# A change to a kernel

A Trainium2 kernel in raw Bass. Each change is traced through the code before it is run; then its result is given, and at the end why.

## The inputs

From the reference program:

~~~python
D_MODEL = 1024
BATCH = 1
SEQ = 512
DEPTH = 2
DEC_BATCH = 1
DEC_SEQ = 32
PAST_LEN = 256
CHUNK = 64
Q_BLOCK = 128
H_A = 4
D_A = D_MODEL // 16
DV_A = 2 * D_A
ATT_WIDTH = H_A * DV_A
H_M = 4
D_M = D_MODEL // 16
ML_WIDTH = H_M * D_M
CONV_CH = D_MODEL // 4
CONV_K = 3
MIX_WIDTH = ATT_WIDTH + ML_WIDTH + CONV_CH
H_X = 4
D_X = D_MODEL // H_X
N_MEM = 256
D_FF = -(-8 * D_MODEL // (3 * 256)) * 256
NUM_BUCKETS = 32
MAX_DISTANCE = 128
EPS = 1e-6
IN_WIDTHS = (H_A * 2 * D_A, H_A * 2 * D_A, H_A * DV_A, ML_WIDTH, ML_WIDTH, ML_WIDTH, ML_WIDTH, H_M, H_M, CONV_CH, CONV_CH, CONV_CH)
IN_COLS = sum(IN_WIDTHS)
kernel_name = 'hybrid_streaming_encoder_step'
~~~

The reference program's inputs, by name, type and shape:

~~~text
x_prompt: float32 [1, 512, 1024]
x_sample: float32 [1, 32, 1024]
mem_prompt: float32 [1, 256, 1024]
cache_att_k: float32 [2, 1, 256, 4, 128]
cache_att_v: float32 [2, 1, 256, 4, 128]
cache_mem_k: float32 [2, 1, 256, 4, 256]
cache_mem_v: float32 [2, 1, 256, 4, 256]
state_mlstm_C: float32 [2, 1, 4, 64, 64]
state_mlstm_n: float32 [2, 1, 4, 64]
state_mlstm_m: float32 [2, 1, 4]
state_conv: float32 [2, 1, 2, 256]
norm_mix: float32 [2, 1024]
w_in: float32 [2, 1024, 3336]
mlstm_gate_bias: float32 [2, 2, 4]
conv_w: float32 [2, 3, 256]
lambda_params: float32 [2, 4, 64]
norm_att_heads: float32 [2, 512]
norm_mlstm_heads: float32 [2, 256]
w_out: float32 [2, 1024, 1024]
norm_cross: float32 [2, 1024]
w_cq: float32 [2, 1024, 1024]
w_ck: float32 [2, 1024, 1024]
w_cv: float32 [2, 1024, 1024]
w_co: float32 [2, 1024, 1024]
norm_ffn: float32 [2, 1024]
w_gate: float32 [2, 1024, 2816]
w_up: float32 [2, 1024, 2816]
w_down: float32 [2, 2816, 1024]
rel_bias: float32 [32, 4]
norm_final: float32 [1024]
~~~

## The kernel

This version passes the check below. Parts that the changes do not touch are left out, as marked.

~~~python
import math
from contextlib import ExitStack
import concourse.bass as bass
import numpy as np
from concourse import mybir
F32 = mybir.dt.float32
F32R = mybir.dt.float32r
I32 = mybir.dt.int32
ALU = mybir.AluOpType
ACT = mybir.ActivationFunctionType
AX = mybir.AxisListType
P = 128
D = 1024
KT = D // P
SEQ, DEC, PAST, N_MEM = 512, 32, 256, 256
DEPTH = 2
T = SEQ + DEC
HALF = T // 2
HALVES = ((0, HALF), (HALF, T))
H_A, D_A, DV_A = 4, 64, 128
H_M, D_M, L_M = 4, 64, 64
NC_M = SEQ // L_M + 1
TM = NC_M * L_M
HC = H_M * NC_M
H_X, D_X = 4, 256
D_FF = 2816
FT = D_FF // P
HID = 8
N_FF = -(-FT // HID)
DOWN = [f"down{f}" for f in range(N_FF)]
EPS = 1e-6
MASKED = -1e30
NQ = SEQ // P
OFF = {}
# ... lines 35 to 39 left out
ML_FILL = [("qa", 1), ("ka", 1)]
ATT_FILL = [("va", 1), ("ck", 0), ("qa", 2), ("ka", 2), ("va", 2), ("qa", 3), ("ka", 3), ("va", 3),
            ("ck", 1), ("cv", 0), ("ck", 2), ("ck", 3), ("cv", 1)]
TAIL_FILL = [("ck", 4), ("ck", 5)]
CROSS_FILL = [[("cq", 2), ("cq", 3), ("cv", 2)], [("cq", 4), ("cq", 5), ("ck", 6), ("ck", 7)],
              [("cq", 6), ("cq", 7), ("cv", 3)]]
FINISHED = (4, 5, 0, 1, 2, 3)
KORD = (0, 1, 4, 5, 6, 7, 2, 3)
C_ID, C_BLK, C_MASK, C_SEL, C_CHUNK = 0, 128, 256, 320, 576
C_ALL = 585
N_IN, U_ST, LAM_C, GB, M_IN, N_PAR = 36, 38, 42, 44, 46, 50
RAW, LA = 3, 1
NHL = LA + 2
# ... lines 53 to 66 left out
def lay_bias(rel_bias):
    rel = np.arange(SEQ)[None, :] - np.arange(P)[:, None] - (SEQ - P)
    n = np.abs(rel)
    f = np.float32
    large = 8 + (np.log(np.maximum(n, 1).astype(f) / f(8)) / f(math.log(128 / 8)) * f(8)).astype(np.int32)
    bucket = np.where(rel > 0, 16, 0) + np.where(n < 8, n, np.minimum(large, 15))
    out = np.ascontiguousarray(rel_bias[bucket].transpose(0, 2, 1))
    out[0:64, :, SEQ - 64:SEQ] = MASKED
    return out
def build_layer(l, units, tiles, early):
# ... lines 77 to 80 left out
        if kind in ("ml", "gates", "o", "b", "c", "h", "qa", "ka", "va"):
            name, jj = (("mq", "mk", "mv")[j // 2], j % 2) if kind == "ml" else (kind, j)
            parts, m = [("w_in", 0, KT, OFF[name] + P * jj, 0)], P
        elif kind in DOWN:
# ... lines 85 to 103 left out
        for n, (before, behind) in enumerate(phases):
# ... lines 105 to 123 left out
    for n, ((kind, j), step) in enumerate(zip([("ml", n) for n in range(6)] + [("o", 0), ("o", 1)], rows)):
# ... lines 125 to 136 left out
    jobs = [(h, i) for h in range(H_A) for i in range(NQ + 1)]
    phases = []
    finish = {0: [("f_square", 4)], 1: [("f_sum", 4)], 2: [("f_scale", 4), ("f_square", 5)], 3: [("f_sum", 5)], 4: [("f_scale", 5)]}
    for n in range(len(jobs) + 3):
        ph, behind = [], []
        if 1 <= n <= len(jobs):
            ph.append(("a_soft", jobs[n - 1]))
        if n < len(jobs):
            ph.append(("a_score", jobs[n]))
        if n >= 3:
            ph.append(("a_mix", jobs[n - 3]))
            if jobs[n - 3][1] == NQ:
                ph.append(("f_square", jobs[n - 3][0]))
                finish[n] = [("f_sum", jobs[n - 3][0])]
                finish[n + 1] = [("f_scale", jobs[n - 3][0])]
        if 2 <= n < len(jobs) + 2:
            ph.append(("a_prob", jobs[n - 2]))
        if n < len(jobs):
            ph.append(("a_exp", jobs[n]))
        behind += finish.get(n, []) if n < len(jobs) + 2 else []
        if n < len(jobs) and jobs[n][1] == NQ and jobs[n][0] + 1 < H_A:
            behind.append(("a_turn", jobs[n][0] + 1))
        phases.append((ph, behind))
    late = KORD[:-1]
    for n, k in enumerate(late):
        ph = phases[(NQ + 1) * (H_A - 1) + n][0]
        ph.insert([i for i, step in enumerate(ph + [("a_exp", 0)]) if step[0] == "a_exp"][0], ("f_split", k))
    weave(phases[:-1], ATT_FILL)
    steps.extend(phases[-1][0])
    weave([([], []) for _ in TAIL_FILL], TAIL_FILL)
    o0, o1 = tile("out", 0), tile("out", 1)
    steps.extend([("f_sum", H_A - 1), o0[0], ("f_scale", H_A - 1), o0[1], ("f_split", KORD[-1]), o1[0], o0[2], o1[1],
                  ("stat", ("out", 0))])
    def residual(kind, m0=0):
        for m in range(m0, KT):
            steps.extend(tile(kind, m))
            if m and kind not in DOWN[:-1]:
                steps.append(("stat", (kind, m - 1)))
        if kind not in DOWN[:-1]:
            steps.append(("stat", (kind, KT - 1)))
# ... lines 177 to 179 left out
    jobs = [(h, i) for h in range(H_X) for i in range(NQ + 1)]
# ... lines 181 to 204 left out
    g0 = tile("gate", 0)
    steps.extend([g0[0], ("norm_sum", 2), g0[1], ("norm", 2), g0[2]])
    for f in range(N_FF):
        for m in range(f * HID, min(FT, (f + 1) * HID)):
            if m:
                steps.extend(tile("gate", m))
            steps.extend(tile("up", m))
        residual(DOWN[f])
    if l == DEPTH - 1:
        steps.extend([("norm_sum", 3), ("norm", 3)] + [("y", k) for k in range(KT)])
    return steps
def banks_of(kind, j):
    banks = {"norm_sum": (2,), "norm": (2, 3),
             "rows_last": (1,), "rows_carry": (2,), "rows_turn": (0,),
             "ml_score": (0, 1, 2, 3), "ml_turn": (0, 1, 2, 3), "ml_state": (0, 2), "ml_out": (1, 3),
             "a_turn": (0, 2), "a_score": (0, 1), "a_prob": (2,), "a_mix": (3,),
             "f_sum": (2,), "f_scale": (2, 3), "x_prob": (2,), "x_mix": (2, 3)}
    if kind == "x_score":
        return (job(j) % 2,)
    return banks.get(kind, ())
def job(j):
    return (NQ + 1) * j[0] + j[1]
class Plan:
    def __init__(self):
        self.units, self.tiles, self.early = [], [], set()
        self.steps = [build_layer(l, self.units, self.tiles, self.early) for l in range(DEPTH)]
        self.layer_units = [1 + max(u for m, _, _, u in self.tiles if m == l) for l in range(DEPTH)]
        self.tile_of = {(l, k, j): (n, u) for n, (l, k, j, u) in enumerate(self.tiles)}
        self.slot_freed, freed = [], [0, 0]
        for n, (_, kind, _, _) in enumerate(self.tiles):
            freed[n % 2] += 1 if kind == "ck" else 2
# ... lines 236 to 244 left out
PLAN = Plan()
SUMS = [[step for step in steps if step[0] in ("norm_sum", "f_sum")] for steps in PLAN.steps]
OUTS = [("y_fm", (P, KT, T)), ("k_fm", (DEPTH, H_A, P, T)), ("mk_fm", (DEPTH, P, KT, N_MEM)),
# ... lines 248 to 253 left out
EVEN_ODD = ((0, D_M), (D_M, P))
def ml_blocks(b):
    return [(b, c) for c in range(NC_M - 1)] if b < 2 else [(0, NC_M - 1), (1, NC_M - 1)]
def att_shape(i):
    return (P, P * i, P * (i + 1)) if i < NQ else (DEC, SEQ, PAST + DEC)
def hybrid_streaming_encoder_step(nc, dram, out):
    ctx = ExitStack()
    with ctx:
        ctx.enter_context(nc.allow_non_contiguous_dma(reason="a few short rows of parameters and states"))
        def sb(name, shape, dt=F32):
            return ctx.enter_context(nc.sbuf_tensor(name, shape, dt))
        def sem(name):
            return ctx.enter_context(nc.semaphore(name))
# ... lines 267 to 282 left out
        ident = const[:, C_ID:C_ID + P]
# ... lines 284 to 305 left out
        def region(name, shape, dt=F32, at=None):
            words = int(np.prod(shape[1:]))
            if at is None:
                at = top[0]
                top[0] += (words + 7) // 8 * 8
            assert at + words <= size, (name, at + words, size)
            return nc.alloc_sbuf_tensor_at(name, shape, dt, offset=base + 4 * at)
# ... lines 313 to 329 left out
        kh = region("kh", [P, 2, T])
        vh = region("vh", [P, T])
        at_vtok = top[0]
        vtok_a = region("vtok_a", [P, 2, NQ + 1, P])
# ... lines 334 to 375 left out
        def bank(name):
            return ctx.enter_context(nc.psum_tensor(name, [P, 512], F32))
        proj = [[bank(f"proj{s}{h}") for h in range(2)] for s in range(2)]
        wk = [bank(f"work{b}") for b in range(4)]
# ... lines 380 to 383 left out
        full = [sem(f"full{b}") for b in range(4)]
        free = [sem(f"free{b}") for b in range(4)]
# ... lines 386 to 390 left out
        class Signals:
            def __init__(self, l):
                def s(name):
                    return sem(f"{name}_{l}")
                self.loads_in, self.rows_spread, self.root_ready = s("loads_in"), s("rows_spread"), s("root_ready")
                self.xn_hi_s, self.xn_lo_s = s("xn_hi_s"), s("xn_lo_s")
                self.xg_hi_s, self.xg_lo_s = s("xg_hi_s"), s("xg_lo_s")
                self.sq_ready, self.sq_added, self.head_sq = s("sq_ready"), s("sq_added"), s("head_sq")
                self.pads_set, self.o_sig, self.biased = s("pads_set"), s("o_sig"), s("biased")
                self.ls_in, self.ls_out = s("ls_in"), s("ls_out")
                self.scan_done, self.carry_done = s("scan_done"), s("carry_done")
                self.gate_in, self.gate_exp = s("gate_in"), s("gate_exp")
                self.diag_done, self.conv_done = s("diag_done"), s("conv_done")
                self.lam_sums, self.lam_exp = s("lam_sums"), s("lam_exp")
                self.ml_exp, self.ml_h = s("ml_exp"), s("ml_h")
                self.past_in = [s("past_in0"), s("past_in1")]
                self.a_neg, self.a_exp, self.a_ready = s("a_neg"), s("a_exp"), s("a_ready")
                self.xmem_in = [s("xmem_in0"), s("xmem_in1")]
                self.x_negd, self.x_ready, self.xo_hi_s = s("x_negd"), s("x_ready"), s("xo_hi_s")
                self.hid_in, self.g_act_s, self.hid_hi_s, self.hid_lo_s = s("hid_in"), s("g_act_s"), s("hid_hi_s"), s("hid_lo_s")
                self.k_stored, self.mk_stored, self.mv_stored = s("k_stored"), s("mk_stored"), s("mv_stored")
                self.v_stored = [s("v_stored0"), s("v_stored1")]
                self.m_stored, self.stored = s("m_stored"), s("stored")
        signals = [Signals(l) for l in range(DEPTH)]
        units, tiles = PLAN.units, PLAN.tiles
        def mixers_stored(e, l):
            e.wait_ge(signals[l].stored, 16 * 8)
            e.wait_ge(signals[l].k_stored, 16 * H_A)
            for r in range(2):
                e.wait_ge(signals[l].v_stored[r], 32 * (H_A // 2))
        def head_tile(k):
            return att_o[:, k, :] if k < H_A else mq[:, k - H_A, 0:T] if k < 6 else oc[:, k - 6, :]
        def next_operand(name, l):
            g = {"out": par[:, l, 8:16], "co": par[:, l, 16:24], DOWN[-1]: par[:, l, 0:8]}[name]
            return (g, xn_hi, xn_lo) if name == DOWN[-1] else (g, xg_hi, xg_lo)
        def stat_at(j):
            return KT * ("out", "co", DOWN[-1]).index(j[0]) + j[1]
        def memory_stored(e, l):
            e.wait_ge(signals[l].mk_stored, 16 * H_X)
            e.wait_ge(signals[l].mv_stored, 16)
        def wide(w):
            return w.rearrange("p k c -> p (k c)").rearrange("p (k c) -> p k c", c=2 * P)
        def token_sums(pe, bank, x, columns):
            n = columns.shape[-1]
            for t in range(NQ):
                nc.tensor.matmul(bank[:, n * t:n * t + n], x[:, P * t:P * t + P], columns, start=True, stop=True)
            return nc.tensor.matmul(bank[0:DEC, n * NQ:n * NQ + n], x[:, SEQ:T], columns, start=True, stop=True)
        def inverse_root(v, settle, n):
            x, w, r = ms[:, 0:n], ms_work[:, 0:n], root[:, 0:n]
            settle(v.tensor_scalar(r.bitcast(I32), x.bitcast(I32), -0.5, float(0x5F3759DF), ALU.mult, ALU.add))
            for step in range(3):
                settle(v.tensor_tensor(w, x, r, ALU.mult))
                settle(v.scalar_tensor_tensor(out=w, in0=w, scalar=-0.5, in1=r, op0=ALU.mult, op1=ALU.mult))
                last = v.scalar_tensor_tensor(out=r, in0=w, scalar=1.5, in1=r, op0=ALU.add, op1=ALU.mult)
                if step < 2:
                    settle(last)
            return last
        def tile_full(e, l, kind, j):
            e.wait_ge(unit_done, PLAN.tile_of[l, kind, j][1] + 1)
        def tile_read(e, l, kind, j):
            n = PLAN.tile_of[l, kind, j][0]
            e.wait_ge(slot_free[n % 2], PLAN.slot_freed[n])
        def bank_full(e, l, kind, j, b):
            e.wait_ge(full[b], PLAN.fills[l, kind, j, b])
        def bank_read(e, l, kind, j, b):
            e.wait_ge(free[b], PLAN.fills[l, kind, j, b])
        def banks_free(e, l, kind, j, banks=None):
            for b in banks_of(kind, j) if banks is None else banks:
                if PLAN.filled_before[l, kind, j][b]:
                    e.wait_ge(free[b], PLAN.filled_before[l, kind, j][b])
        with nc.Block() as block:
            @block.sync
            def _(sp):
                def load(dst, src, s):
                    sp.dma_start(dst, src).then_inc(s, 16)
                load(g_first[:], dram["g_first"], p_g)
                load(xT[:, 0:2, :], dram["x"][:, 0:2, :], p_x[0])
# ... lines 468 to 476 left out
                for l in range(DEPTH):
                    S = signals[l]
                    def weights(n):
                        if n < len(units):
                            if n >= RAW:
                                sp.wait_ge(split_lo, n - RAW + 1)
                            load(raw[:, n % RAW], dram["weights"][n].rearrange("p (k c) -> p k c", c=P), raw_in[n % RAW])
                    def to(name):
                        return out[name][l:l + 1]
                    def load_past(h):
                        r = h % 2
                        load(past_kT[:, r], dram["past_kT"][l, h], S.past_in[r])
                        load(past_v[:, r], dram["past_v"][l, h], S.past_in[r])
                    def load_memory(h):
                        r = h % 2
                        load(xkT[:, r], dram["mem_kT"][l, h], S.xmem_in[r])
                        load(xv[:, r], dram["mem_v"][l, h], S.xmem_in[r])
                    for kind, j in PLAN.steps[l]:
                        if kind == "loads":
                            if l:
                                sp.wait_ge(unit_done, PLAN.layer_units[l - 1])
                            load(lam_in[:], dram["lam_in"][l], S.loads_in)
                            load(c_in[:], dram["state_C"][l], S.loads_in)
                            load_past(0)
                            load_past(1)
                        elif kind == "unit":
# ... lines 503 to 511 left out
                            if u["kind"] == "out" and u["j"] == 0:
                                sp.wait_ge(S.xn_lo_s, KT)
                                mixers_stored(sp, l)
                                load_memory(0)
                                load_memory(1)
                            if u["kind"] == "gates":
                                sp.wait_ge(S.biased, 1)
                                for q in range(2):
                                    for h in range(H_M):
                                        load(rows[h * NC_M:(h + 1) * NC_M, q, :],
                                             gst[h:h + 1, q, :].rearrange("o (c t) -> o c t", c=NC_M), S.rows_spread)
                            if u["kind"] == "b" and u["j"] == 1:
                                sp.wait_ge(S.conv_done, 2)
                                for k in range(2):
                                    load(to("p_conv").rearrange("l b j (k p) -> p (l b j) k", p=P)[:, :, k], u_out[:, k, 0, :], S.stored)
# ... lines 527 to 533 left out
                                tile_read(sp, l, "cv", H_X - 1)
                                tile_read(sp, l, "cv", H_X - 2)
                                load(to("p_mem_v").rearrange("l b (t p) h d -> p (l b t) (h d)", p=P), mv[:], S.mv_stored)
                        elif kind == "rows_turn":
                            sp.wait_ge(S.carry_done, 1)
                            load(to("p_mlstm_m").rearrange("l b h -> l (b h)"), rown[:, 120:124], S.m_stored)
                            load(to("s_mlstm_m").rearrange("l b h -> l (b h)"), rown[:, 124:128], S.m_stored)
                        elif kind == "ml_out" and j == 2:
                            for b in (0, 2):
                                bank_read(sp, l, "ml_state", 2, b)
                            for n, name in ((0, "p"), (2, "s")):
                                load(to(name + "_mlstm_C").rearrange("l b (hp two) d v -> (two d) (l b hp) v", two=2), c_fin[:, n:n + 2, :], S.stored)
                                load(to(name + "_mlstm_n").rearrange("l b (hp two) d -> (two d) (l b hp)", two=2), n_fin[:, n:n + 2], S.stored)
                        elif kind == "a_turn":
                            h, r = j, j % 2
                            for b in (0, 2):
                                bank_read(sp, l, "a_turn", h, b)
                            load(out["p_att_v"][l, h], vtok_a[:, r, 0:NQ, :], S.v_stored[r])
                            load(out["s_att_v"][l, h], vtok_a[0:DEC, r, NQ, :], S.v_stored[r])
                            tile_read(sp, l, "ka", h)
                            load(out["k_fm"][l, h], kh[:, r, :], S.k_stored)
                        elif kind == "a_mix" and j[1] == NQ:
                            if j[0] + 2 < H_A:
                                bank_full(sp, l, kind, j, 3)
                                load_past(j[0] + 2)
                        elif kind == "x_mix" and j[1] == 1 and j[0] + 2 < H_X:
                            bank_full(sp, l, kind, j, 3)
                            bank_full(sp, l, kind, j, 2)
                            load_memory(j[0] + 2)
                        elif kind == "y":
                            sp.wait_ge(y_done, j + 1)
                            load(out["y_fm"][:, j, :], y[:, j, :], e_out)
                for S in signals:
                    sp.wait_ge(S.stored, 16 * 8)
                    sp.wait_ge(S.m_stored, 32)
                    sp.wait_ge(S.k_stored, 16 * H_A)
                    sp.wait_ge(S.mk_stored, 16 * H_X)
                    sp.wait_ge(S.mv_stored, 16)
                    for r in range(2):
                        sp.wait_ge(S.v_stored[r], 32 * (H_A // 2))
                sp.wait_ge(e_out, 16 * KT)
            @block.tensor
            def _(pe):
                mm, tp = nc.tensor.matmul, nc.tensor.transpose
                for l in range(DEPTH):
                    S = signals[l]
                    def operand(u, k):
                        kind, kk = u["kind"], u["k0"] + k
                        if kind in ("ck", "cv"):
                            return mem_hi[:, kk, :], mem_lo[:, kk, :]
                        if kind == "co":
                            if u["j"] == 0:
                                bank_read(pe, l, "x_mix", (kk // 2, kk % 2), 2)
                                bank_read(pe, l, "x_mix", (kk // 2, kk % 2), 3)
                            return xn_hi[:, kk, :], xn_lo[:, kk, :]
# ... lines 589 to 596 left out
                        if kind == "gates":
                            if l:
                                pe.wait_ge(signals[l - 1].xg_lo_s, 2 * KT + kk + 1)
                            else:
                                pe.wait_ge(p_xl, kk + 1)
# ... lines 602 to 606 left out
                        kind, t = u["kind"], u["tile"]
# ... lines 608 to 637 left out
                    for kind, j in PLAN.steps[l]:
# ... lines 639 to 642 left out
                        elif kind == "norm_sum":
                            if j:
                                pe.wait_ge(S.sq_added, (KT - 1) * j)
                            elif l:
                                pe.wait_ge(signals[l - 1].sq_added, (KT - 1) * 3)
                            else:
                                pe.wait_ge(p_set, 1)
                                pe.wait_ge(p_add, KT - 1)
                            token_sums(pe, wk[2], ssum, ones[:, 0:1]).then_inc(full[2], 1)
                        elif kind in ("norm", "f_scale"):
                            if (l, kind, j) == (0, "norm", 0):
# ... lines 654 to 670 left out
                        elif kind == "rows_last":
                            pe.wait_ge(S.scan_done, 1)
                            mm(wk[1][0:1, 0:HC], rows[:, 3, 63:64], ident[0:HC, 0:HC], start=True, stop=True)
                            mm(wk[1][0:1, 64:64 + HC], rows[:, 6, 63:64], ident[0:HC, 0:HC], start=True, stop=True).then_inc(full[1], 1)
                        elif kind == "rows_carry":
                            pe.wait_ge(S.carry_done, 1)
                            mm(wk[2][0:HC, 0:1], rown[0:1, 0:HC], one_t[0:1, 0:1], start=True, stop=True).then_inc(full[2], 1)
                        elif kind == "rows_turn":
                            pe.wait_ge(S.gate_exp, 3)
                            tp(wk[0][0:L_M, 0:HC], rows[:, 4, :], ident[0:HC, 0:HC])
                            tp(wk[0][0:L_M, 64:64 + HC], rows[:, 11, :], ident[0:HC, 0:HC]).then_inc(full[0], 1)
                        elif kind == "ml_score":
                            blocks = ml_blocks(j)
                            w = L_M * len(blocks)
                            pe.wait_ge(S.diag_done, 3)
                            def spread(bank, q, more):
                                if j < 2:
                                    return mm(bank[:, 0:w], const[0:HC, C_SEL + P * j:C_SEL + P * j + P],
                                              diag[:, q, 0:8, :], start=True, stop=not more)
                                for n in range(2):
                                    last = mm(bank[:, L_M * n:L_M * n + L_M], const[0:HC, C_SEL + P * n:C_SEL + P * n + P],
                                              diag[:, q, 8, :], start=True, stop=not more)
                                    if more:
                                        last = mm(bank[:, L_M * n:L_M * n + L_M], ident, const[:, C_MASK:C_MASK + L_M],
                                                  start=False, stop=True)
                                return last
# ... lines 697 to 701 left out
                            if j < 2:
                                last = mm(wk[0][:, 0:w].rearrange("p (c t) -> p c t", t=L_M), ident,
                                          const[:, None, C_MASK:C_MASK + L_M].broadcast_to([P, 8, L_M]), start=False, stop=True)
                            last.then_inc(full[0], 1)
                            spread(wk[3], 1, False).then_inc(full[3], 1)
                            for n, (hp, c) in enumerate(blocks):
                                cc = slice(L_M * c, L_M * c + L_M)
                                for a, b in EVEN_ODD:
                                    last = mm(wk[1][a:b, L_M * n:L_M * n + L_M], mk[a:b, hp, cc], mq[a:b, hp, cc], start=True, stop=True)
                            last.then_inc(full[1], 1)
                            spread(wk[2], 2, False).then_inc(full[2], 1)
                        elif kind == "ml_turn":
                            blocks = ml_blocks(j)
                            per = len(blocks) // 2
                            for src, b0 in ((mvv, 0), (mk, 2)):
                                for n, (hp, c) in enumerate(blocks):
# ... lines 718 to 721 left out
                                    if n % per == per - 1:
                                        last.then_inc(full[b0 + n // per], 1)
                        elif kind == "ml_state":
                            blocks = ml_blocks(j)
                            for b in range(4):
                                bank_read(pe, l, "ml_turn", j, b)
                            for n in range(len(blocks)):
                                for a, b in EVEN_ODD:
                                    last = mm(wk[0][a:b, L_M * n:L_M * n + L_M], k_ml[a:b, n, :], v_ml[a:b, n, :], start=True, stop=True)
                            last.then_inc(full[0], 1)
                            for n in range(len(blocks)):
                                for a, b in EVEN_ODD:
                                    last = mm(wk[2][a:b, n:n + 1], k_ml[a:b, n, :], ones[a:b, 0:1], start=True, stop=True)
                            last.then_inc(full[2], 1)
                        elif kind == "ml_out":
                            blocks = ml_blocks(j)
# ... lines 738 to 742 left out
                            for what, bk in (("den", 3), ("num", 1)):
                                for n, (hp, c) in enumerate(blocks):
                                    cc = slice(L_M * n, L_M * n + L_M)
                                    for a, b in EVEN_ODD:
                                        if j < 2:
                                            state = None if c == 0 else (c_ml[a:b, c - 1, :], n_ml[a:b, c - 1:c])
                                        else:
                                            state = (c_in[a:b, n, :], par[a:b, l, N_IN + n:N_IN + n + 1])
                                        lhs = v_ml[a:b, n, :] if what == "num" else ones[a:b, 0:L_M]
                                        last = mm(wk[bk][a:b, cc], lhs, s_ml[a:b, n, :], start=True, stop=state is None)
                                        if state:
                                            lhs = state[0] if what == "num" else state[1].broadcast_to([D_M, D_M])
                                            last = mm(wk[bk][a:b, cc], lhs, q_ml[a:b, n, :], start=False, stop=True)
                                last.then_inc(full[bk], 1)
                        elif kind == "a_turn":
                            h, r = j, j % 2
                            tile_read(pe, l, "va", h)
                            tile_read(pe, l, "ka", h)
                            tile_read(pe, l, "qa", h)
                            banks_free(pe, l, kind, j, [0])
                            for t in range(NQ):
                                last = tp(wk[0][:, P * t:P * t + P], vh[:, P * t:P * t + P], ident)
                            last.then_inc(full[0], 1)
                            banks_free(pe, l, kind, j, [2])
                            tp(wk[2][0:DEC, 0:P], vh[:, SEQ:T], ident).then_inc(full[2], 1)
                        elif kind == "a_score":
                            (h, i), r = j, j[0] % 2
                            m, q0, nk = att_shape(i)
                            if i == NQ:
                                pe.wait_ge(S.past_in[r], 32 * (h // 2 + 1))
                            for c in range(2):
                                a, b = D_A * c, D_A * c + D_A
                                q = qh[a:b, r, q0:q0 + m]
                                if i < NQ:
                                    last = mm(wk[c][0:m, 0:nk], q, kh[a:b, r, 0:nk], start=True, stop=True)
                                else:
                                    mm(wk[c][0:m, 0:PAST], q, past_kT[a:b, r, :], start=True, stop=True)
                                    last = mm(wk[c][0:m, PAST:nk], q, kh[a:b, r, SEQ:T], start=True, stop=True)
                                last.then_inc(full[c], 1)
                        elif kind == "a_prob":
                            (h, i) = j
                            m, q0, nk = att_shape(i)
                            pe.wait_ge(S.a_ready, job(j) + 1)
                            for t in range((nk + P - 1) // P):
                                kk = min(P, nk - P * t)
                                last = tp(wk[2][0:kk, m * t:m * t + m], s_a[0:m, job(j) % 3, 0, P * t:P * t + kk], ident[0:m, 0:m])
                            last.then_inc(full[2], 1)
                        elif kind == "a_mix":
                            (h, i), r = j, j[0] % 2
                            m, q0, nk = att_shape(i)
                            bank_read(pe, l, "a_prob", j, 2)
                            bank_read(pe, l, "a_turn", h, 0)
                            bank_read(pe, l, "a_turn", h, 2)
                            nt = (nk + P - 1) // P
                            for t in range(nt):
                                kk = min(P, nk - P * t)
                                v = vtok_a[:, r, t, :] if i < NQ else past_v[:, r, t, :] if t < 2 else vtok_a[0:DEC, r, NQ, :]
                                last = mm(wk[3][:, 0:m], v, aT[0:kk, job(j) % 2, m * t:m * t + m], start=(t == 0), stop=(t == nt - 1))
                            last.then_inc(full[3], 1)
                        elif kind == "f_sum":
                            pe.wait_ge(S.head_sq, FINISHED.index(j) + 1)
                            token_sums(pe, wk[2], sq[:, 0, :], ones[:, 0:1] if j < H_A else const[:, C_BLK:C_BLK + P:D_M]).then_inc(full[2], 1)
                        elif kind == "x_score":
                            (h, i), r = j, j[0] % 2
                            m, q0, _ = att_shape(i)
                            tile_read(pe, l, "cq", 2 * h)
                            tile_read(pe, l, "cq", 2 * h + 1)
                            if i == NQ:
                                pe.wait_ge(S.xmem_in[r], 32 * (h // 2 + 1))
                            for d in range(2):
                                last = mm(wk[job(j) % 2][0:m, 0:N_MEM], qc[:, r, d, q0:q0 + m],
                                          mkT[:, 2 * h + d, :] if i < NQ else xkT[:, r, d, :], start=(d == 0), stop=(d == 1))
                            last.then_inc(full[job(j) % 2], 1)
                        elif kind == "x_prob":
                            (h, i) = j
                            m = att_shape(i)[0]
                            pe.wait_ge(S.x_ready, job(j) + 1)
                            for t in range(2):
                                last = tp(wk[2][:, m * t:m * t + m], xp[0:m, job(j) % 3, P * t:P * t + P], ident[0:m, 0:m])
                            last.then_inc(full[2], 1)
                        elif kind == "x_mix":
                            (h, d), r = j, j[0] % 2
# ... lines 825 to 827 left out
                            for t in range(2):
                                last = mm(wk[3][:, 0:SEQ], mv[:, t, c:c + P], pT[:, r, t, 0:SEQ], start=(t == 0), stop=(t == 1))
                            last.then_inc(full[3], 1)
                            banks_free(pe, l, kind, j, [2])
                            for t in range(2):
                                last = mm(wk[2][:, 0:DEC], xv[:, r, t, P * d:P * d + P], pT[:, r, t, SEQ:T], start=(t == 0), stop=(t == 1))
                            last.then_inc(full[2], 1)
            @block.scalar
            def _(act):
# ... lines 837 to 849 left out
                for l in range(DEPTH):
                    S = signals[l]
                    def settle(ins):
                        own[0] += 1
                        ins.then_inc(own_act, 1)
                        act.wait_ge(own_act, own[0])
                    def split(n):
                        if n < len(units):
                            act.wait_ge(raw_in[n % RAW], 16 * (n // RAW + 1))
                            if n >= NHL:
                                act.wait_ge(unit_done, n - NHL + 1)
                            u = units[n]
                            nt = u["nk"] * u["m"] // P
                            af(w_hi[:, n % NHL, 0:nt, :], raw[:, n % RAW, 0:nt, :], ACT.Copy).then_inc(split_hi, 1)
# ... lines 864 to 887 left out
                    for kind, j in PLAN.steps[l]:
# ... lines 889 to 995 left out
                        elif kind == "x_exp":
# ... lines 997 to 1002 left out
                            af(xp[0:m, r, :], wk[n % 2][0:m, 0:N_MEM], ACT.Exp, bias=x_neg[0:m, r:r + 1], scale=D_X ** -0.5,
                               accum_out=x_sum[0:m, r:r + 1]).then_inc(free[n % 2], 1)
                        elif kind == "x_prob":
                            (h, i) = j
                            m, q0, _ = att_shape(i)
                            bank_full(act, l, kind, j, 2)
                            if h >= 2:
                                bank_full(act, l, "x_mix", (h - 2, 1), 2)
                            af(pT[:, h % 2, :, q0:q0 + m], wk[2][:, 0:2 * m].rearrange("p (t m) -> p t m", t=2), ACT.Copy).then_inc(free[2], 1)
                        elif kind == "x_mix":
                            k = 2 * j[0] + j[1]
# ... lines 1014 to 1020 left out
            def _(dve):
# ... lines 1022 to 1037 left out
                for l in range(DEPTH):
                    S = signals[l]
                    def settle(ins):
                        own[0] += 1
                        ins.then_inc(own_dve, 1)
                        dve.wait_ge(own_dve, own[0])
                    def split(n):
                        if n < len(units):
                            dve.wait_ge(split_hi, n + 1)
                            u, r, s = units[n], n % RAW, n % NHL
                            nt = u["nk"] * u["m"] // P
                            v.tensor_tensor(w_lo[:, s, 0:nt, :], raw[:, r, 0:nt, :],
                                            w_hi[:, s, 0:nt, :].bitcast(F32), ALU.subtract).then_inc(split_lo, 1)
                    def evacuate(n):
# ... lines 1052 to 1055 left out
                        def scaled(dst, by=1.0, rows=slice(0, P)):
                            for h, (a, b) in enumerate(HALVES):
                                src = proj[s][h][rows, 0:HALF]
                                if by == 1.0:
                                    last = v.tensor_tensor(dst[:, a:b], src, rstd[rows, a:b], ALU.mult)
                                else:
                                    last = v.scalar_tensor_tensor(out=dst[:, a:b], in0=src, scalar=by, in1=rstd[rows, a:b],
                                                                  op0=ALU.mult, op1=ALU.mult)
                                last.then_inc(slot_free[s], 1)
                            return last
# ... lines 1066 to 1075 left out
                        elif kind == "ml":
                            scaled((mq, mk, mvv)[j // 2][:, j % 2, :], D_M ** -0.5 if j // 2 == 1 else 1.0)
                        elif kind == "o":
                            scaled(mo[:, j, :])
                        elif kind == "c":
                            scaled(cbuf)
                            tile_read(dve, l, kind, j)
                            settle(v.tensor_tensor(cbuf[:], cbuf[:], rstd[:], ALU.mult))
                        elif kind in ("qa", "ka"):
                            if j >= 2:
                                bank_full(dve, l, "a_score", (j - 2, NQ), 1)
                            if kind == "qa":
                                scaled(qh[:, j % 2, :], D_A ** -0.5)
                            else:
                                if j >= 2:
                                    dve.wait_ge(S.k_stored, 16 * (j - 1))
                                scaled(kh[:, j % 2, :])
                        elif kind == "va":
                            if j >= 1:
                                bank_full(dve, l, "a_turn", j - 1, 2)
                            scaled(vh)
                        elif kind == "cq":
                            if j >= 4:
                                bank_full(dve, l, "x_score", (j // 2 - 2, NQ), job((j // 2 - 2, NQ)) % 2)
                            scaled(qc[:, (j // 2) % 2, j % 2, :])
                        elif kind == "h":
                            v.tensor_copy(ubuf[:, SEQ + 2:SEQ + 4], par[:, l, U_ST + 2 * j:U_ST + 2 * j + 2])
                            v.tensor_tensor(ubuf[:, 2:2 + HALF], cbuf[:, 0:HALF], proj[s][0][:, 0:HALF], ALU.mult).then_inc(slot_free[s], 1)
                            k = SEQ - HALF
                            v.tensor_tensor(ubuf[:, 2 + HALF:2 + SEQ], cbuf[:, HALF:SEQ], proj[s][1][:, 0:k], ALU.mult)
                            v.tensor_tensor(ubuf[:, 4 + SEQ:4 + T], cbuf[:, SEQ:T], proj[s][1][:, k:HALF], ALU.mult).then_inc(slot_free[s], 1)
# ... lines 1107 to 1135 left out
                    def roots(kind, j, width, heads):
                        n = (NQ + 1) * heads
                        m = n - heads
                        v.tensor_scalar(ms[:, 0:m], wk[2][:, 0:m], 1.0 / width, EPS, ALU.mult, ALU.add)
                        v.tensor_scalar(ms[0:DEC, m:n], wk[2][0:DEC, m:n], 1.0 / width, EPS, ALU.mult, ALU.add).then_inc(free[2], 1)
                        bank_read(dve, l, kind, j, 2)
                        inverse_root(v, settle, n).then_inc(S.root_ready, 1)
                    def scan(path, op):
                        for n, (a, b) in enumerate(zip(path, path[1:])):
                            d = 1 << n
                            v.tensor_copy(rows[:, b, 0:d], rows[:, a, 0:d])
                            settle(v.tensor_tensor(rows[:, b, d:L_M], rows[:, a, d:L_M], rows[:, a, 0:L_M - d], op))
                    for kind, j in PLAN.steps[l]:
# ... lines 1149 to 1204 left out
                            def at(o, c):
                                return rown[:, o:o + HC].rearrange("o (h c) -> o h c", c=NC_M)[:, :, c]
# ... lines 1207 to 1234 left out
                        elif kind == "rows_turn":
# ... lines 1236 to 1238 left out
                            v.tensor_copy(gcol[L_M:P], src[:, :, 1, :])
                            v.tensor_copy(wcol[:], wk[0][0:L_M, 64:64 + HC]).then_inc(free[0], 1)
                            bank_read(dve, l, kind, j, 0)
                        elif kind == "lam":
# ... lines 1243 to 1251 left out
                        elif kind == "ml_score":
# ... lines 1253 to 1256 left out
                            gc = gcol[:, j, 0:8, None] if j < 2 else gcol[:, :, NC_M - 1:NC_M]
                            v.tensor_tensor(w_ml[:, 0:w, :], ps[0], gc.broadcast_to([P, w, L_M]), ALU.add).then_inc(free[0], 1)
                            bank_full(dve, l, kind, j, 3)
                            q = mq[:, j, 0:SEQ].rearrange("p (n t) -> p n t", t=L_M) if j < 2 else mq[:, :, SEQ:TM]
                            v.tensor_tensor(q_ml[:, 0:w, :], q, ps[3], ALU.mult)
                            v.tensor_copy(dec[:, 0:w, None], ps[3][:, :, L_M - 1:L_M]).then_inc(free[3], 1)
                            dve.wait_ge(S.ml_exp, j + 1)
                            bank_full(dve, l, kind, j, 1)
                            v.tensor_tensor(s_ml[:, 0:w, :], w_ml[:, 0:w, :], ps[1], ALU.mult).then_inc(free[1], 1)
                        elif kind == "ml_turn":
                            per = len(ml_blocks(j)) // 2
                            wc = wcol[:].rearrange("p (h c) -> p h c", c=NC_M)
                            for n in range(2):
                                bank_full(dve, l, kind, j, 2 + n)
                                src = wk[2 + n][0:L_M, 0:P * per].rearrange("p (n e v) -> p n e v", e=2, v=D_M)
                                for e, (a, b) in enumerate(EVEN_ODD):
                                    wt = wc[:, 2 * j + e, per * n:per * n + per, None] if j < 2 else wc[:, 2 * n + e, NC_M - 1:NC_M, None]
                                    last = v.tensor_tensor(k_ml[a:b, per * n:per * n + per, :], src[:, :, e, :],
                                                           wt.broadcast_to([L_M, per, D_M]), ALU.mult)
                                last.then_inc(free[2 + n], 1)
                        elif kind == "ml_state":
                            for b in (0, 2):
                                bank_full(dve, l, kind, j, b)
                            bank_read(dve, l, "ml_score", j, 3)
                            def update(n, before, after, final):
                                for x, bk, c in ((0, 0, slice(L_M * n, L_M * n + L_M)), (1, 2, slice(n, n + 1))):
                                    if before is None:
                                        last = v.tensor_copy(after[x], wk[bk][:, c])
                                    else:
                                        last = v.scalar_tensor_tensor(out=after[x], in0=before[x], scalar=dec[:, n:n + 1],
                                                                      in1=wk[bk][:, c], op0=ALU.mult, op1=ALU.add)
                                    if final:
                                        last.then_inc(free[bk], 1)
                                if not final:
                                    settle(last)
# ... lines 1292 to 1298 left out
                        elif kind == "ml_out":
# ... lines 1300 to 1303 left out
                            settle(v.scalar_tensor_tensor(out=dn[:, 0:w, :], in0=ps[3], scalar=-1.0, in1=fl[:, 0:w, :],
                                                          op0=ALU.mult, op1=ALU.max))
                            v.tensor_tensor(dn[:, 0:w, :], dn[:, 0:w, :], ps[3], ALU.max).then_inc(free[3], 1)
                            bank_read(dve, l, kind, j, 3)
                            settle(v.reciprocal(dn[:, 0:w, :], dn[:, 0:w, :]))
                            bank_full(dve, l, kind, j, 1)
                            h = mq[:, j, 0:SEQ].rearrange("p (n t) -> p n t", t=L_M) if j < 2 else mq[:, :, SEQ:TM]
                            v.tensor_tensor(h, dn[:, 0:w, :], ps[1], ALU.mult).then_inc(free[1], 1)
                            if j == 2:
                                bank_read(dve, l, kind, j, 1)
                                dve.wait_ge(S.o_sig, 1)
                                for hp in range(2):
                                    v.tensor_tensor(mq[:, hp, 0:T], mq[:, hp, 0:T], mo[:, hp, :], ALU.mult).then_inc(S.ml_h, 1)
                                dve.wait_ge(S.ml_h, 2)
                        elif kind == "a_turn":
                            h, r = j, j % 2
                            if h >= 2:
                                dve.wait_ge(S.v_stored[r], 32 * (h // 2))
                            bank_full(dve, l, kind, j, 0)
                            v.tensor_copy(vtok_a[:, r, 0:NQ, :], wk[0][:].rearrange("p (t d) -> p t d", t=NQ)).then_inc(free[0], 1)
                        elif kind == "a_score":
                            (h, i), n = j, job(j)
                            m, q0, nk = att_shape(i)
                            bs = bias[0:m, h, SEQ - nk:SEQ] if i < NQ else bias[0:m, h, P:P + nk]
                            p2 = n % 3
                            if n == 0:
                                dve.wait_ge(S.stored, 16 * 8)
                                dve.wait_ge(p_bias, 16)
                            if n >= 3:
                                bank_full(dve, l, "a_prob", divmod(n - 3, NQ + 1), 2)
                            for c in range(2):
                                bank_full(dve, l, kind, j, c)
                                v.tensor_tensor_reduce(s_a[0:m, p2, c, 0:nk], wk[c][0:m, 0:nk], bs, 1.0, -3e38,
                                                       ALU.add, ALU.max, s_max[0:m, p2, c:c + 1]).then_inc(free[c], 1)
                            for c in range(2):
                                bank_read(dve, l, kind, j, c)
# ... lines 1340 to 1352 left out
                        elif kind == "f_scale":
                            g = par[:, l, 24 + j:25 + j]
                            for b, (c0, c1) in ((2, (SEQ, T)), (3, (0, SEQ))):
                                bank_full(dve, l, kind, j, b)
                                x = head_tile(j)[:, c0:c1]
                                v.scalar_tensor_tensor(out=x, in0=x, scalar=g, in1=wk[b][:, 0:c1 - c0], op0=ALU.mult, op1=ALU.mult).then_inc(free[b], 1)
                        elif kind == "f_split":
                            dve.wait_ge(S.xn_hi_s, KORD.index(j) + 1)
# ... lines 1361 to 1371 left out
                        elif kind == "x_mix":
                            k = 2 * j[0] + j[1]
                            dve.wait_ge(S.xo_hi_s, 2 * k + 1)
                            v.tensor_tensor(xn_lo[:, k, 0:SEQ], wk[3][:, 0:SEQ], xn_hi[:, k, 0:SEQ].bitcast(F32), ALU.subtract).then_inc(free[3], 1)
                            dve.wait_ge(S.xo_hi_s, 2 * k + 2)
                            v.tensor_tensor(xn_lo[:, k, SEQ:T], wk[2][:, 0:DEC], xn_hi[:, k, SEQ:T].bitcast(F32), ALU.subtract).then_inc(free[2], 1)
            @block.gpsimd
            def _(pool):
                nc.gpsimd.memset(one_t[:], 1.0)
                nc.gpsimd.memset(ones[:], 1.0).then_inc(p_set, 1)
def kernel(**inputs):
# ... lines 1383 to 1387 left out
    def rows(a):
        return np.moveaxis(a.reshape(a.shape[:-1] + (-1, P)), -1, 0)
# ... lines 1390 to 1425 left out
    for name, a in sent.items():
        arrays[f"in_{name}"] = a
        dram[name] = nc.dram_tensor(f"in_{name}", a.shape, mybir.dt.from_np(a.dtype), kind="ExternalInput").ap()
    for name, shape in OUTS:
        out[name] = nc.dram_tensor(f"out_{name}", shape, F32, kind="ExternalOutput").ap()
# ... lines 1431 to 1444 left out
~~~

## The check

Each version is built for the chip and then run in the instruction-level simulator with its race detector on. The run must end, and the outputs must be finite and agree with the reference within bounds. A version can fail by a data race, a semaphore race, a deadlock, NaN or inf, wrong values, a read of memory that it has not written, or a refusal by the build. The simulator fills memory that was never written with NaN and refuses most reads of bytes that still belong to an earlier tile. The race detector takes semaphore waits and drains, with what follows from them, as order. Queue order serves between TensorE's matmuls and transposes, except in the row-tile case below; on another engine it does not order a compute instruction's write after an earlier compute instruction's read, whatever the distance. It also counts as data races, when nothing orders them, two engines on one PSUM bank and 32-partition quadrant, reads included; two matmuls from different row tiles of one tiling mode into one bank and quadrant; and two Pool instructions in which different Q7 cores both read or both write the same 16 partitions, the cores being counted from each operand's start partition. A wait on an engine's compute instruction covers its earlier compute instructions. Most reads of SBUF or PSUM bytes last written under another tensor's name are refused, padding included.

## Change 1, to the kernel above

~~~diff
--- before.py
+++ after.py
@@ -154,8 +154,8 @@
         if n < len(jobs):
             ph.append(("a_exp", jobs[n]))
         behind += finish.get(n, []) if n < len(jobs) + 2 else []
-        if n < len(jobs) and jobs[n][1] == NQ and jobs[n][0] + 1 < H_A:
-            behind.append(("a_turn", jobs[n][0] + 1))
+        if n < len(jobs) and jobs[n][1] == 0 and jobs[n][0]:
+            behind.append(("a_turn", jobs[n][0]))
         phases.append((ph, behind))
     late = KORD[:-1]
     for n, k in enumerate(late):
@@ -217,7 +217,7 @@
     banks = {"norm_sum": (2,), "norm": (2, 3),
              "rows_last": (1,), "rows_carry": (2,), "rows_turn": (0,),
              "ml_score": (0, 1, 2, 3), "ml_turn": (0, 1, 2, 3), "ml_state": (0, 2), "ml_out": (1, 3),
-             "a_turn": (0, 2), "a_score": (0, 1), "a_prob": (2,), "a_mix": (3,),
+             "a_turn": (2, 3), "a_score": (0, 1), "a_prob": (2,), "a_mix": (3,),
              "f_sum": (2,), "f_scale": (2, 3), "x_prob": (2,), "x_mix": (2, 3)}
     if kind == "x_score":
         return (job(j) % 2,)
@@ -408,15 +408,16 @@
                 self.xmem_in = [s("xmem_in0"), s("xmem_in1")]
                 self.x_negd, self.x_ready, self.xo_hi_s = s("x_negd"), s("x_ready"), s("xo_hi_s")
                 self.hid_in, self.g_act_s, self.hid_hi_s, self.hid_lo_s = s("hid_in"), s("g_act_s"), s("hid_hi_s"), s("hid_lo_s")
-                self.k_stored, self.mk_stored, self.mv_stored = s("k_stored"), s("mk_stored"), s("mv_stored")
+                self.mk_stored, self.mv_stored = s("mk_stored"), s("mv_stored")
+                self.k_stored = [s("k_stored0"), s("k_stored1")]
                 self.v_stored = [s("v_stored0"), s("v_stored1")]
                 self.m_stored, self.stored = s("m_stored"), s("stored")
         signals = [Signals(l) for l in range(DEPTH)]
         units, tiles = PLAN.units, PLAN.tiles
         def mixers_stored(e, l):
             e.wait_ge(signals[l].stored, 16 * 8)
-            e.wait_ge(signals[l].k_stored, 16 * H_A)
             for r in range(2):
+                e.wait_ge(signals[l].k_stored[r], 16 * (H_A // 2))
                 e.wait_ge(signals[l].v_stored[r], 32 * (H_A // 2))
         def head_tile(k):
             return att_o[:, k, :] if k < H_A else mq[:, k - H_A, 0:T] if k < 6 else oc[:, k - 6, :]
@@ -546,12 +547,12 @@
                                 load(to(name + "_mlstm_n").rearrange("l b (hp two) d -> (two d) (l b hp)", two=2), n_fin[:, n:n + 2], S.stored)
                         elif kind == "a_turn":
                             h, r = j, j % 2
-                            for b in (0, 2):
+                            for b in (2, 3):
                                 bank_read(sp, l, "a_turn", h, b)
                             load(out["p_att_v"][l, h], vtok_a[:, r, 0:NQ, :], S.v_stored[r])
                             load(out["s_att_v"][l, h], vtok_a[0:DEC, r, NQ, :], S.v_stored[r])
                             tile_read(sp, l, "ka", h)
-                            load(out["k_fm"][l, h], kh[:, r, :], S.k_stored)
+                            load(out["k_fm"][l, h], kh[:, r, :], S.k_stored[r])
                         elif kind == "a_mix" and j[1] == NQ:
                             if j[0] + 2 < H_A:
                                 bank_full(sp, l, kind, j, 3)
@@ -566,10 +567,10 @@
                 for S in signals:
                     sp.wait_ge(S.stored, 16 * 8)
                     sp.wait_ge(S.m_stored, 32)
-                    sp.wait_ge(S.k_stored, 16 * H_A)
                     sp.wait_ge(S.mk_stored, 16 * H_X)
                     sp.wait_ge(S.mv_stored, 16)
                     for r in range(2):
+                        sp.wait_ge(S.k_stored[r], 16 * (H_A // 2))
                         sp.wait_ge(S.v_stored[r], 32 * (H_A // 2))
                 sp.wait_ge(e_out, 16 * KT)
             @block.tensor
@@ -759,10 +760,10 @@
                             tile_read(pe, l, "va", h)
                             tile_read(pe, l, "ka", h)
                             tile_read(pe, l, "qa", h)
-                            banks_free(pe, l, kind, j, [0])
+                            banks_free(pe, l, kind, j, [3])
                             for t in range(NQ):
-                                last = tp(wk[0][:, P * t:P * t + P], vh[:, P * t:P * t + P], ident)
-                            last.then_inc(full[0], 1)
+                                last = tp(wk[3][:, P * t:P * t + P], vh[:, P * t:P * t + P], ident)
+                            last.then_inc(full[3], 1)
                             banks_free(pe, l, kind, j, [2])
                             tp(wk[2][0:DEC, 0:P], vh[:, SEQ:T], ident).then_inc(full[2], 1)
                         elif kind == "a_score":
@@ -791,7 +792,7 @@
                             (h, i), r = j, j[0] % 2
                             m, q0, nk = att_shape(i)
                             bank_read(pe, l, "a_prob", j, 2)
-                            bank_read(pe, l, "a_turn", h, 0)
+                            bank_read(pe, l, "a_turn", h, 3)
                             bank_read(pe, l, "a_turn", h, 2)
                             nt = (nk + P - 1) // P
                             for t in range(nt):
@@ -1088,7 +1089,7 @@
                                 scaled(qh[:, j % 2, :], D_A ** -0.5)
                             else:
                                 if j >= 2:
-                                    dve.wait_ge(S.k_stored, 16 * (j - 1))
+                                    dve.wait_ge(S.k_stored[j % 2], 16 * (j // 2))
                                 scaled(kh[:, j % 2, :])
                         elif kind == "va":
                             if j >= 1:
@@ -1319,8 +1320,8 @@
                             h, r = j, j % 2
                             if h >= 2:
                                 dve.wait_ge(S.v_stored[r], 32 * (h // 2))
-                            bank_full(dve, l, kind, j, 0)
-                            v.tensor_copy(vtok_a[:, r, 0:NQ, :], wk[0][:].rearrange("p (t d) -> p t d", t=NQ)).then_inc(free[0], 1)
+                            bank_full(dve, l, kind, j, 3)
+                            v.tensor_copy(vtok_a[:, r, 0:NQ, :], wk[3][:].rearrange("p (t d) -> p t d", t=NQ)).then_inc(free[3], 1)
                         elif kind == "a_score":
                             (h, i), n = j, job(j)
                             m, q0, nk = att_shape(i)
~~~

### Trace

1. The hunks in order.
 - build_layer: `a_turn` of head h = 1, 2, 3 moves from behind phase 5h-1 to behind phase 5h.
 - banks_of: `a_turn` goes from (0, 2) to (2, 3).
 - Signals: `k_stored` becomes a list of two.
 - mixers_stored: waits for 16*2 on each.
 - SP: `a_turn` waits for banks 2 and 3, and the K store increments `k_stored[r]`.
 - SP tail: both semaphores are awaited.
 - PE: `a_turn` transposes into wk[3]; `a_mix` waits for `a_turn` bank 3.
 - DVE `ka`: waits `k_stored[j % 2]` for 16*(j//2).
 - DVE `a_turn`: copies from wk[3] and increments free[3].

2. Phase order, with jobs numbered 5h+i. Phase 5 holds a_soft 4, a_score 5, a_mix 2, a_prob 3, a_exp 5, then behind it a_turn 1. The old place was behind phase 4. The first consumer is a_mix of job 5 at n = 8. For head 2 these are phases 10 and 13, and for head 3 phases 15 and 18. Each turn precedes its mixes in every queue. Head 0's turn is placed in left-out lines.

3. Does a_score now lose a wait? The old a_turn ran before a_score (h, 0), and its PE code has `tile_read(pe, l, "ka", h)` and `tile_read(pe, l, "qa", h)`. The a_score branch has no tile_read, and a_turn now stands behind a_score 5h. So the order of the qh and kh writes before the matmul must come from another wait.

4. The bank wait of a_score is the candidate. The a_score branch shows no banks_free, so the general call must be in the left-out lines 639 to 642; the explicit calls with `[0]` or `[2]` mark exceptions. With a_turn off bank 0, filled_before for a_score 5 on banks 0 and 1 is a_score 4. Its free increments come from DVE's `tensor_tensor_reduce(...).then_inc(free[c], 1)`. The `scaled` evacuations of qa and ka are also on DVE. A wait on an engine's compute instruction covers its earlier compute instructions, so it suffices that ka h is evacuated before DVE's a_score 5h-1.

5. Placement of those tiles. qa 1 and ka 1 are in ML_FILL, before attention. For the rest, weave is left out, so an even spread is only an estimate. If ck takes two steps and the others three, ATT_FILL has 35 steps over 22 phases, about 1.6 per phase. ka 2 ends at step 11, near phase 6 or 7, against a need before DVE's a_score 9. ka 3 ends at step 20, near phase 12, against a_score 14. Both hold with a margin of more than a phase, so the missing tile_read is replaced by the free[0] and free[1] waits.

6. vh: va 2 overwrites it after `bank_full(dve, l, "a_turn", j - 1, 2)`, that is after a_turn 1. PE's last read of vh is the transpose that increments full[2], after the four into wk[3], and TensorE matmuls complete in program order (the Trainium skill, "TensorE: Matmul & The Clock Gate"). Could va 2 be evacuated before a_turn 1 in DVE order and block? By the same estimate va 2 ends at step 14, phase 8, and a_turn 1 is at 5. va 3 ends at step 23, phase 14, and a_turn 2 is at 10, a_turn 3 at 15. The order va h, then a_turn h, is kept and even eased by the delay.

7. Bank 3. At phase 5, PE fills it with a_mix 2 and then a_turn 1. `banks_free(pe, l, kind, j, [3])` waits for a_mix 2's reader, whose step is earlier on every queue. The DVE copy waits for full[3]. a_mix 3 at phase 6 needs free[3] from that copy through the general call. f_scale also uses bank 3: it stands at phases 2 and 4, then at 8, 13 and 18, so it shares no phase with turns at 5, 10 and 15. PSUM collisions between engines on one bank and quadrant are errors (the Trainium skill, "PSUM — Partial Sum Buffer"); here the full and free pair separates them. wk[3] holds 512 fp32, exactly four 128-column transposes, and start partitions are 0, so shape and operand rules hold.

8. Is free[3] a semaphore race, with different engines incrementing it? The a_mix reader's lines are left out. If it is ACT, its increment N-1 is awaited by PE before the a_turn fill, DVE increments N only after full[3], and the next a_mix waits for N. The increments form one chain.

9. Does DVE block on itself? Its a_turn 1 wait needs PE past a_prob 3, which needs a_ready 4. The a_soft 3 step stands in phase 4, and the a_exp steps it needs are earlier. a_exp 5 depends on DVE's a_score 5, also earlier. PE's bank 2 part needs a_prob 3's reader, before a_turn on its queue. No cycle appears.

10. vtok_a: head 2 writes slot 0 at phase 10. The last a_mix of head 0, job 4, is at phase 7, and full[3] of a_turn 2 comes after it on PE. The stores of head 0 are covered by `dve.wait_ge(S.v_stored[r], 32 * (h // 2))` = 32. The 32-row copy from wk[2] is on a left-out branch, still on bank 2. a_mix waits for banks 3 and 2 of a_turn before reading either part.

11. k_stored. Slot 0 receives heads 0 and 2, slot 1 heads 1 and 3, so each totals 32, which equals `16 * (H_A // 2)`. ka 2 waits for slot 0 at 16, from head 0's store; ka 3 waits for slot 1 at 16, from head 1's store, issued behind phase 5, well before its evacuation. A DMA's full 16 means landed; on slot 0, head 2's store is issued only after ka 2's write, which awaited 16, so two stores never mix. Slot 1 is the same.

12. SP blocks at a_turn one phase later, still in the common step order, so weight loads for earlier steps are already issued. load_past for head 2 is at phase 7, after it. The semaphores grow by one per layer, to about 47 per layer. An unseen use of `a_turn` bank 0 or of scalar `k_stored` cannot be excluded, but every printed one is converted.

13. Forecast: no printed line yields a fault. The riskiest new access is PE's read of kh and qh in a_score (h, 0) ahead of a_turn's tile_read; it is closed by the free[c] increment of DVE's preceding a_score reduce, given the general banks_free. The remaining doubt is the unseen weave placement and the left-out ACT lines. A pass is expected.

Verdict before the run: it passes the check (chance of passing: 84 in 100).

### Result

The version passed the check. It also gave the right result on a Trainium2 chip.

## Why change 1 passed

A near version failed with a semaphore race:

~~~text
SemaphoreRace: DVE (I-18636) waits for semaphore $174 k_stored_0 >= 32, which can be met by SP (I-203) (incremented it to 32) and also by SP (I-216) (incremented it to 48): on hardware the wait may pass after either.
~~~

From that version to this one:

~~~diff
--- before.py
+++ after.py
@@ -409,5 +409,6 @@
                 self.x_negd, self.x_ready, self.xo_hi_s = s("x_negd"), s("x_ready"), s("xo_hi_s")
                 self.hid_in, self.g_act_s, self.hid_hi_s, self.hid_lo_s = s("hid_in"), s("g_act_s"), s("hid_hi_s"), s("hid_lo_s")
-                self.k_stored, self.mk_stored, self.mv_stored = s("k_stored"), s("mk_stored"), s("mv_stored")
+                self.mk_stored, self.mv_stored = s("mk_stored"), s("mv_stored")
+                self.k_stored = [s("k_stored0"), s("k_stored1")]
                 self.v_stored = [s("v_stored0"), s("v_stored1")]
                 self.m_stored, self.stored = s("m_stored"), s("stored")
@@ -416,6 +417,6 @@
         def mixers_stored(e, l):
             e.wait_ge(signals[l].stored, 16 * 8)
-            e.wait_ge(signals[l].k_stored, 16 * H_A)
             for r in range(2):
+                e.wait_ge(signals[l].k_stored[r], 16 * (H_A // 2))
                 e.wait_ge(signals[l].v_stored[r], 32 * (H_A // 2))
         def head_tile(k):
@@ -552,5 +553,5 @@
                             load(out["s_att_v"][l, h], vtok_a[0:DEC, r, NQ, :], S.v_stored[r])
                             tile_read(sp, l, "ka", h)
-                            load(out["k_fm"][l, h], kh[:, r, :], S.k_stored)
+                            load(out["k_fm"][l, h], kh[:, r, :], S.k_stored[r])
                         elif kind == "a_mix" and j[1] == NQ:
                             if j[0] + 2 < H_A:
@@ -567,8 +568,8 @@
                     sp.wait_ge(S.stored, 16 * 8)
                     sp.wait_ge(S.m_stored, 32)
-                    sp.wait_ge(S.k_stored, 16 * H_A)
                     sp.wait_ge(S.mk_stored, 16 * H_X)
                     sp.wait_ge(S.mv_stored, 16)
                     for r in range(2):
+                        sp.wait_ge(S.k_stored[r], 16 * (H_A // 2))
                         sp.wait_ge(S.v_stored[r], 32 * (H_A // 2))
                 sp.wait_ge(e_out, 16 * KT)
@@ -1089,5 +1090,5 @@
                             else:
                                 if j >= 2:
-                                    dve.wait_ge(S.k_stored, 16 * (j - 1))
+                                    dve.wait_ge(S.k_stored[j % 2], 16 * (j // 2))
                                 scaled(kh[:, j % 2, :])
                         elif kind == "va":
~~~

The easiest place to break is reuse of `kh`: `ka` 3 overwrites slot 1, so head 1's store must have landed. The near version keeps one counter for all heads, and `16 * (j - 1)` gives 32 for j = 3. Its message shows DVE's wait for `k_stored_0 >= 32` meetable by SP I-203 (to 32) and by SP I-216 (to 48). The likely pair is the K stores of heads 1 and 2, since the message names no heads. Nothing there orders the later store's increment after the wait or after the earlier store's increment.

The rule behind the message: an increment that a `>=` wait does not count is harmless when it is ordered after the wait or after the increments that it counts. The Trainium skill's DMA page gives the hazard: with two DMAs in flight on one semaphore, early completions of the second can fill the count for the first.

With `S.k_stored[r]` and `16 * (j // 2)`, `ka` 2 and `ka` 3 each wait for 16 on their own slot. The next increment of that semaphore belongs to head j. SP issues it after `tile_read(sp, l, "ka", h)`, which needs `scaled(kh[:, j % 2, :])`, itself behind the wait. Order is closed whatever the weave does.

The single counter also stands in the passing kernel, where `a_turn` came one phase earlier. What ordered it there depends on `weave` and is not printed. Bank 3 is guarded by the converted full and free waits.

The trace in hindsight. The forecast was right. Step 11 decided it: the two totals of 32, the waits for 16, and head j's store issued only after the write of `ka` j. It did not say that the old shared counter would race once the turns move. The recounts hold: turns at 5, 10 and 15, 47 semaphores per layer. Step 5, and step 6's tile placement, rest on an estimate of left-out `weave`; steps 4, 7 and 8 lean on the left-out general `banks_free` call or the left-out `a_mix` reader. The pass settles those doubts for this schedule in the simulator, and the chip run gave right values.

To carry over. When a change moves a DMA store relative to waits on a counter shared by several slots, check whether the next store's increment is ordered after the wait for the previous one or after the previous store's increment. With one semaphore per slot, look for the line that issues the next store only after the waiter's own write.
